# A change to a kernel

A Trainium2 kernel in raw Bass. Each change is traced through the code before it is run; then its result is given, and at the end why.

## The inputs

From the reference program:

~~~python
D_MODEL = 1024
BATCH = 1
SEQ = 512
DEPTH = 1
DEC_BATCH = 8
DEC_SEQ = 4
PAST_LEN = 4096
PAGE_SIZE = 128
MIX_WIDTH = 2 * D_MODEL
SSD_WIDTH = MIX_WIDTH // 2
SSD_HEAD_DIM = 64
SSD_HEADS = SSD_WIDTH // SSD_HEAD_DIM
SSD_GROUPS = 2
SSD_STATE = 64
SSD_CHUNK = 128
SSD_CONV_DIM = SSD_WIDTH + 2 * SSD_GROUPS * SSD_STATE
LRU_WIDTH = MIX_WIDTH - SSD_WIDTH
LRU_BLOCKS = 16
LRU_BLOCK_DIM = LRU_WIDTH // LRU_BLOCKS
LRU_C = 8.0
CONV_W = 4
IN_PROJ_DIM = SSD_WIDTH + SSD_CONV_DIM + SSD_HEADS + 2 * LRU_WIDTH
PEER_HEADS = 8
PEER_KEYS = 128
PEER_EXPERTS = PEER_KEYS * PEER_KEYS
PEER_TOPK = 16
PEER_QDIM = 256
PEER_HALF = PEER_QDIM // 2
PEER_BLOCK = 256
PLE_DIM = 256
EPS = 1e-6
kernel_name = 'hymba_ssd_rglru_peer_step'
~~~

The reference program's inputs, by name, type and shape:

~~~text
x_prompt: float32 [1, 512, 1024]
x_sample: float32 [8, 4, 1024]
state_ssd: float32 [1, 8, 16, 64, 64]
state_ssd_conv: float32 [1, 8, 3, 1280]
state_lru: float32 [1, 8, 1024]
state_lru_conv: float32 [1, 8, 3, 1024]
p_prompt: float32 [1, 1, 512, 256]
p_sample: float32 [1, 8, 4, 256]
norm_mix: float32 [1, 1024]
w_in: float32 [1, 1024, 4368]
conv_ssd_w: float32 [1, 4, 1280]
conv_ssd_b: float32 [1, 1280]
dt_bias: float32 [1, 16]
a_log: float32 [1, 16]
d_skip: float32 [1, 16]
norm_ssd: float32 [1, 1024]
conv_lru_w: float32 [1, 4, 1024]
conv_lru_b: float32 [1, 1024]
w_rgate: float32 [1, 16, 64, 64]
b_rgate: float32 [1, 1024]
w_igate: float32 [1, 16, 64, 64]
b_igate: float32 [1, 1024]
lru_lambda: float32 [1, 1024]
norm_lru: float32 [1, 1024]
w_out: float32 [1, 2048, 1024]
norm_ffn: float32 [1, 1024]
peer_wq: float32 [1, 1024, 2048]
peer_keys: float32 [1, 8, 2, 128, 128]
peer_u: float32 [1, 16384, 1024]
peer_v: float32 [1, 16384, 1024]
norm_ple_gate: float32 [1, 1024]
w_ple_gate: float32 [1, 1024, 1024]
w_ple_proj: float32 [1, 256, 1024]
norm_ple_out: float32 [1, 1024]
norm_final: float32 [1024]
~~~

## The kernel

This version passes the check below. Parts that the changes do not touch are left out, as marked.

~~~python
import concourse.bass as bass
from concourse import mybir
from contextlib import ExitStack
F32 = mybir.dt.float32
F32R = mybir.dt.float32r
BF16 = mybir.dt.bfloat16
U32 = mybir.dt.uint32
ALU = mybir.AluOpType
ACT = mybir.ActivationFunctionType
AX = mybir.AxisListType
ds = bass.ds
P = 128
D = 1024
ND = D // P
NP = 512
NB, LB = 8, 4
T = NP + NB * LB
HT = T // 2
CW = 4
NH, HD, NS, NG = 16, 64, 64, 2
HG = NH // NG
NC = NP // P
NXS = (D + 2 * NG * NS) // P
NXC = NXS + ND
PADP = CW - 1 + NP
PADT = PADP + NB * (CW - 1 + LB)
NCV = PADT - (CW - 1)
EPS = 1e-6
PH, PK, TK = 8, 128, 16
# ... lines 30 to 37 stand in the diff
NGB = DT // GTK
NU = DT // 4
NCD = 80
GCOL = NDB * 64 + TK
IDC = 160
XL0, GA0, ZZ0, XB0, OL0, OS0 = 1, 9, 17, 25, 35, 43
NW = OS0 + ND
# ... lines 45 to 50 left out
for _name, _n in [("norm_mix", ND), ("conv_w", CW * NXC), ("conv_b", NXC), ("norm_ssd", ND), ("b_r", ND),
# ... lines 52 to 68 left out
class Shared:
    def __init__(self, nc, ctx):
        self.nc, self.ctx, self.named = nc, ctx, {}
        base = (nc.sbuf_base + 63) // 64 * 64
        (self.h, self.ident, self.ones, self.par, self.epsc), self.free = plan(
            nc, base, ("h", [P, ND, T], F32), ("ident", [P, P], F32), ("ones", [P, P], F32),
            ("par", [P, NCOL], F32), ("epsc", [P, 1], F32))
        self.free = (self.free + 63) // 64 * 64
        self.PS = ctx.enter_context(nc.psum_tensor("PS", [P, 8, 512], F32))
# ... lines 78 to 81 left out
    def pair(self, s, m=P):
        return self.PS[0:m, 2 * s:2 * s + 2, 0:HT]
# ... lines 84 to 86 left out
    def norm_act(self, a, r, src, sq, rstd, ready=None, more=0):
        S = self.sem
        for k in range(ND):
            if r * ND + k >= 2:
                a.wait_ge(S("sq_free"), r * ND + k - 1)
            if ready:
                a.wait_ge(S(ready), more + k + 1)
            a.activation(sq[:, k % 2, :], src[:, k, :], ACT.Square).then_inc(S("sq_ready"), 1)
        a.wait_ge(S("sq_free"), (r + 1) * ND)
        if r >= 1:
            a.wait_ge(S("normed"), r * ND)
        a.activation(halves(rstd[:, :]), self.pair(3), ACT.Sqrt, scale=1.0 / D, bias=self.epsc[:, 0:1]
                     ).then_inc(S("root"), 1)
    def norm_pe(self, pe, r, sq):
        S = self.sem
        for k in range(ND):
            pe.wait_ge(S("sq_ready"), r * ND + k + 1)
            for q in range(2):
                m = pe.matmul(self.pair(3)[:, q, :], self.ones[:, :], sq[:, k % 2, q * HT:(q + 1) * HT],
                              start=(k == 0), stop=(k == ND - 1))
            m.then_inc(S("sq_free"), 1)
    def norm_dve(self, v, r, src, dst, g, rstd):
        S = self.sem
        v.wait_ge(S("root"), r + 1)
# ... lines 111 to 117 left out
        self.S, self.uw, self.vn = sh.sem, uw, vn
# ... lines 119 to 138 left out
def mixer(nc, sh, ring, x, wm, par, head, w_rg, w_ig, conv_in, s0, lru0, ssd_p, ssd_s, conv_o, lru_o):
    S, PS, pair, col = sh.sem, sh.PS, sh.pair, sh.col
    h, ident, ones, epsc, par_sb = sh.h, sh.ident, sh.ones, sh.epsc, sh.par
    SL = ND * T * 4
    def at(name, offset, shape, dt=F32):
        return nc.alloc_sbuf_tensor_at(name, shape, dt, offset=offset)
    def after(offset, size):
        return offset + (size + 63) // 64 * 64
    (xl, gg, sq, cin, cout, mask, mask2, TM, nacm, lv, lo_), A2 = plan(
        nc, sh.free, ("xl", [P, ND, T], F32), ("gg", [P, ND, T], F32), ("sq", [P, 2, T], F32),
        ("cin", [P, NXC, NB, CW - 1], F32), ("cout", [P, NXC, 27], F32), ("mask", [P, P], F32),
# ... lines 150 to 158 left out
    A6 = A5 + NXS * T * 4
    A7 = after(A6, 4 * PADT * 4)
# ... lines 161 to 165 left out
    xn = at("xn", A2 + SL, [P, ND, T])
    xhi = at("xhi", A2, [P, ND, T], F32R)
    xlo = at("xlo", A2 + SL, [P, ND, T], F32R)
    ylh = at("ylh", sh.free, [P, ND, T], F32R)
    yll = at("yll", sh.free + SL, [P, ND, T], F32R)
    ig = at("ig", AT, [P, ND, T])
    av = at("av", AT + SL, [P, 4, T])
    th = at("th", AT + SL + SL // 2, [P, 4, T])
    rg = at("rg", A5, [P, ND, T])
    dtw = at("dtw", A5, [NH, 6, T])
    smask = at("smask", A5 + 6 * T * 4, [NH, T])
    wr = at("wr", A4, [P, ND, P])
    wi = at("wi", A4 + 4096, [P, ND, P])
    dts, acs, eacs, wts = [at(nm, A4 + 8192 + q * T * 4, [NH, T]) for q, nm in
                           enumerate(("dts", "acs", "eacs", "wts"))]
    sz = at("sz", A4, [P, ND, T])
    xs = at("xs", A5, [P, NXS, T])
    xpad = at("xpad", A6, [P, 2, PADT])
    ctmp = at("ctmp", A6 + (2 * PADT * 4 + 31) // 32 * 32, [P, 2, PADT])
# ... lines 185 to 190 left out
    L = [at("L0", LA, [P, NH, P]), at("L1", LA + 8192, [P, NH, P]),
         at("L2", A2, [P, NH, P]), at("L3", A2 + 8192, [P, NH, P])]
    s0s = at("s0s", LA, [P, HG, NB, HD])
# ... lines 194 to 198 left out
    assert _ <= AT
    sq8 = at("sq8", A2, [P, ND, T])
    sq8l = at("sq8l", AT + SL, [P, ND, T])
# ... lines 202 to 207 stand in the diff
    eacd = nc.dram_tensor("eacd", [NC, NH, P], F32, kind="Internal").ap()
    acss = nc.dram_tensor("acss", [NH, 32], F32, kind="Internal").ap()
    eacss = nc.dram_tensor("eacss", [NH, 32], F32, kind="Internal").ap()
# ... lines 211 to 216 left out
    def sync(sp):
# ... lines 218 to 220 left out
            sp.dma_start(Wr[:, n % 2, :, :], wm[n, :, :, :]).then_inc(S("wf%d" % (n % 2)), 16)
        def spread(dst, src, parts, sem):
            sp.dma_start(dst, src.partition_broadcast(parts)).then_inc(S(sem), 16)
# ... lines 224 to 230 stand in the diff
        load(0)
        load(1)
# ... lines 233 to 235 left out
        for n in range(2, NW):
# ... lines 237 to 243 left out
            if n == 12:
                sp.wait_ge(S("spa"), 9)
                for dst, dss, src in ((acsd, acss, acs), (eacd, eacss, eacs)):
# ... lines 247 to 249 left out
            if n == 31:
                sp.wait_ge(S("root"), 2)
# ... lines 252 to 258 left out
                    spread(ces[g * 64:g * 64 + 64, :, :].rearrange("p j l -> p (j l)"),
                           eacss[g * HG:(g + 1) * HG, :].rearrange("j l -> (j l)"), 64, "abs")
# ... lines 261 to 273 stand in the diff
                sp.wait_ge(S("ymm"), 2)
                spread_e(3)
# ... lines 276 to 280 left out
        sp.wait_ge(S("mm"), OS0 + 5)
# ... lines 282 to 286 left out
    def pool(g):
        k = S("const")
        g.memset(ones[:, :], 1.0).then_inc(k, 1)
# ... lines 290 to 336 left out
        def tails(i):
            s = i % 2
            g.wait_ge(S("evac"), 3 * (i + 1))
            g.tensor_copy(cout[:, chan(i), 0:3], xpad[:, s, NP:PADP]).then_inc(S("cout_s"), 1)
            g.tensor_copy(cout[:, chan(i), 3:27].rearrange("p (b t) -> p b t", b=NB),
                          xpad[:, s, PADP:PADT].rearrange("p (b t) -> p b t", b=NB)[:, :, LB:LB + CW - 1]
                          ).then_inc(S("cout_s"), 1)
# ... lines 344 to 346 left out
        for i in range(NXC):
            tails(i)
            if i + 2 < NXC:
# ... lines 350 to 354 left out
        g.wait_ge(S("act_c"), 2 * NXC)
# ... lines 356 to 359 left out
    def tensor(pe):
        def pair_free(n):
# ... lines 362 to 364 left out
            elif i is not None:
# ... lines 366 to 370 left out
            elif n < OS0:
                pe.wait_ge(S("ole"), n - OL0 + 1)
            else:
                pe.wait_ge(S("ose"), 2 * (n - OS0 + 1))
        def tile(n):
            s = n % 2
            m = NH if n == 0 else P
            b_hi, b_lo = (xhi, xlo) if n < OL0 else (ylh, yll) if n < OS0 else (yh, yl)
# ... lines 379 to 381 left out
            for k in range(ND):
# ... lines 383 to 386 left out
                if n == OS0:
                    pe.wait_ge(S("sll"), ND + k + 1)
                for w_sb, x_sb, first, last in ((Whi, b_hi, k == 0, False), (Whi, b_lo, False, False),
                                                (Wlo, b_hi, False, k == ND - 1)):
                    for q in range(2):
                        r = pe.matmul(pair(s, m)[:, q, :], w_sb[:, s, k, 0:m], x_sb[:, k, q * HT:(q + 1) * HT],
                                      start=first, stop=last)
            r.then_inc(S("mm"), 1)
        def lru_gate(m):
            pe.wait_ge(S("act_c"), 2 * (m + 1))
# ... lines 397 to 399 left out
            for w_sb, b in ((wr, 2), (wi, 3)):
                for q in range(2):
                    r = pe.matmul(pair(b)[:, q, :], w_sb[:, m, :], xl[:, m, q * HT:(q + 1) * HT],
# ... lines 403 to 415 left out
        def sums(r, k, src):
            pe.wait_ge(S("sq_ready"), r * ND + k + 1)
            for q in range(2):
                m = pe.matmul(pair(3)[:, q, :], ones[:, :], src[:, q * HT:(q + 1) * HT],
                              start=(k == 0), stop=(k == ND - 1))
            m.then_inc(S("sq_free"), 1)
        def b_tokens():
            pe.wait_ge(S("act_c"), 2 * (ND + 1))
# ... lines 424 to 427 left out
        def cb():
            pe.wait_ge(S("act_c"), 2 * (ND + 2))
# ... lines 430 to 437 left out
        def sample_cb():
            pe.wait_ge(S("bcz"), 4)
            pe.wait_ge(S("root"), 2)
            pe.matmul(PS[0:64, 6, 0:32], BZ[:, :], xs[:, 9, NP:T], start=True, stop=True)
            pe.transpose(PS[0:64, 6, P:2 * P], BZ[:, :], ident[:, :]).then_inc(S("cbp"), 1)
        def xs_tokens(c):
            pe.wait_ge(S("act_c"), 2 * NXC)
# ... lines 445 to 460 left out
        def outputs(c):
# ... lines 462 to 469 left out
            for hd in range(NH):
# ... lines 471 to 474 left out
                if c >= 1:
                    r = slice(g * 64, g * 64 + 64)
                    m = pe.matmul(out, ST[r, (c - 1) % 2, j * HD:(j + 1) * HD], ce[r, c % 2, j, :],
# ... lines 478 to 516 left out
        sh.norm_pe(pe, 0, sq)
        for n in range(NW):
# ... lines 519 to 523 left out
            if n == 26:
                for k in range(ND):
                    sums(1, k, sq8l[:, k, :])
# ... lines 527 to 546 left out
            if OS0 <= n < OS0 + 4:
                sample_state(2 * (n - OS0))
                sample_state(2 * (n - OS0) + 1)
            if n == OS0:
                pe.wait_ge(S("sad"), 5)
# ... lines 552 to 564 stand in the diff
            a.wait_ge(S("wf%d" % s), 16 * (n // 2 + 1))
            if n >= 2:
                a.wait_ge(S("mm"), n - 1)
            a.copy(Whi[:, s, :, :], Wr[:, s, :, :]).then_inc(S("whi"), 1)
        def conv_in_(i, n):
# ... lines 570 to 573 left out
            if i >= 2:
                a.wait_ge(S("cv"), 3 * (i - 1))
                a.wait_ge(S("cout_s"), 2 * (i - 1))
            pr = PS[:, 2 * (n % 2):2 * (n % 2) + 2, :]
            a.copy(xpad[:, s, CW - 1:CW - 1 + HT], pr[:, 0, 0:HT]).then_inc(S("evac"), 1)
            a.copy(xpad[:, s, CW - 1 + HT:PADP], pr[:, 1, 0:NP - HT]).then_inc(S("evac"), 1)
            a.copy(xpad[:, s, PADP:PADT].rearrange("p (b t) -> p b t", b=NB)[:, :, CW - 1:],
                   pr[:, 1, NP - HT:HT].rearrange("p (b t) -> p b t", b=NB)).then_inc(S("evac"), 1)
            a.wait_ge(S("evac"), 3 * (i + 1))
            a.wait_ge(S("pad_prep"), i + 1)
            if i >= 2:
                a.wait_ge(S("act_c"), 2 * (i - 1))
            a.activation(ctmp[:, s, 0:NCV], xpad[:, s, 0:NCV], ACT.Identity, scale=col("conv_w", chan(i)),
                         bias=col("conv_b", chan(i))).then_inc(S("cv0"), 1)
        def conv_out(i):
# ... lines 589 to 594 left out
            a.activation(dst[:, 0:NP], ctmp[:, s, 0:NP], func).then_inc(S("act_c"), 1)
            a.activation(dst[:, NP:T].rearrange("p (b t) -> p b t", b=NB),
                         ctmp[:, s, PADP:PADT].rearrange("p (b t) -> p b t", b=NB)[:, :, 0:LB], func
                         ).then_inc(S("act_c"), 1)
        def sigmoids(m):
            a.wait_ge(S("rg_mm"), m + 1)
            a.activation(halves(rg[:, m, :]), pair(2), ACT.Sigmoid, bias=col("b_r", m)).then_inc(S("sig"), 1)
            a.activation(halves(ig[:, m, :]), pair(3), ACT.Sigmoid, bias=col("b_i", m)).then_inc(S("sig"), 1)
# ... lines 603 to 613 left out
        def root(m):
            a.wait_ge(S("l1ma"), 2 * (m + 1))
            a.activation(th[:, m % 4, :], th[:, m % 4, :], ACT.Sqrt).then_inc(S("lroot"), 1)
        def square(r, k, dst, src):
            a.activation(dst, src, ACT.Square).then_inc(S("sq_ready"), 1)
        def norm_root(r, dst):
            a.wait_ge(S("sq_free"), (r + 1) * ND)
            a.activation(halves(dst), pair(3), ACT.Sqrt, scale=1.0 / D, bias=epsc[:, 0:1]).then_inc(S("root"), 1)
# ... lines 622 to 628 left out
        for k in range(ND):
            a.wait_ge(S("x_in%d" % (k // 4)), 32)
            if k >= 2:
                a.wait_ge(S("sq_free"), k - 1)
            square(0, k, sq[:, k % 2, :], h[:, k, :])
# ... lines 634 to 639 left out
        for n in range(1, NW + 1):
            p = n - 1
            i = conv_of(p)
            if i is not None:
# ... lines 644 to 648 left out
            if GA0 <= p < ZZ0:
                a.wait_ge(S("mm"), p + 1)
                a.copy(halves(gg[:, p - GA0, :]), pair(p % 2)).then_inc(S("gze"), 1)
            if ZZ0 <= p < XB0:
# ... lines 653 to 656 left out
                a.copy(halves(sz[:, p - ZZ0, :]), pair(p % 2)).then_inc(S("gze"), 1)
# ... lines 658 to 688 left out
            if n == 16:
                a.preload_act_table(ACT.Sqrt)
                for m in range(4):
                    root(m)
                a.preload_act_table(ACT.Sigmoid)
            if n == 18:
                a.preload_act_table(ACT.Gelu_apprx_tanh)
                for q in range(2):
                    a.wait_ge(S("gze"), ND)
                    a.activation(gg[:, 4 * q:4 * q + 4, :], gg[:, 4 * q:4 * q + 4, :], ACT.Gelu_apprx_tanh
# ... lines 699 to 712 left out
            if n == 21:
                a.preload_act_table(ACT.Sqrt)
                for m in range(4, ND):
                    root(m)
# ... lines 717 to 758 left out
            if n == 42:
# ... lines 760 to 762 left out
                a.activation(sq8[:, :, NP:T], xs[:, 0:ND, NP:T], ACT.Square).then_inc(S("sq_ready"), ND)
# ... lines 764 to 768 left out
                    ring.hi(a, m)
            if n >= OS0 + 2:
# ... lines 771 to 780 stand in the diff
        w = S("spv")
        def lo(n):
# ... lines 783 to 786 left out
        def conv(i):
            s = i % 2
            v.wait_ge(S("cv0"), i + 1)
            for k in range(1, CW):
                if k > 1:
                    v.wait_ge(S("cv"), 3 * i + k - 1)
                v.scalar_tensor_tensor(out=ctmp[:, s, 0:NCV], in0=xpad[:, s, k:k + NCV],
                                       scalar=col("conv_w", k * NXC + chan(i)), in1=ctmp[:, s, 0:NCV],
                                       op0=ALU.mult, op1=ALU.add).then_inc(S("cv"), 1)
# ... lines 796 to 801 left out
        def one_minus(m):
# ... lines 803 to 807 left out
            v.scalar_tensor_tensor(out=th[:, q, :], in0=rg[:, m, :], scalar=1.0, in1=th[:, q, :], op0=ALU.add,
                                   op1=ALU.mult).then_inc(S("l1ma"), 1)
        def scan_in(m0):
# ... lines 811 to 818 left out
            v.tensor_tensor(ig[:, m0:m0 + 4, NP:T:LB], ig[:, m0:m0 + 4, NP:T:LB], lt[:, :, :], ALU.add
                            ).then_inc(u, 1)
            v.memset(av[:, :, NP:T:LB], 0.0).then_inc(u, 1)
        def scan(m):
            v.wait_ge(S("lsi"), m // 4 * 7 + 7)
            v.tensor_tensor_scan(out=rg[:, m, :], data0=av[:, m % 4, :], data1=ig[:, m, :], initial=0.0,
                                 op0=ALU.mult, op1=ALU.add).then_inc(S("scan"), 1)
# ... lines 826 to 859 left out
        def state_add(c):
# ... lines 861 to 865 left out
            else:
# ... lines 867 to 870 left out
                                ).then_inc(S("stu"), 1)
                v.wait_ge(S("stu"), 2 * c)
# ... lines 873 to 879 stand in the diff
                            xs[:, 9:10, chunk(c)].broadcast_to([P, HG, P]), ALU.mult).then_inc(S("cem"), 1)
        def y_add(c):
            v.wait_ge(S("ymm"), c + 1)
            v.wait_ge(S("szs"), 2)
            for b in range(2):
                for t in range(4 * b, 4 * b + 4):
                    m = v.scalar_tensor_tensor(out=xs[:, t, chunk(c)], in0=xs[:, t, chunk(c)], scalar=col("d_skip", t),
                                               in1=PS[:, 4 + b, (t % 4) * P:(t % 4 + 1) * P], op0=ALU.mult, op1=ALU.add)
# ... lines 888 to 892 left out
        def lru_add(d):
# ... lines 894 to 896 left out
            v.tensor_tensor(hs, hs, pair(n % 2), ALU.add).then_inc(S("ole"), 1)
        def ssd_add(d):
            n = OS0 + d
# ... lines 900 to 903 left out
            v.tensor_tensor(halves(tmp[:, :]), pair(n % 2), halves(rstdB[:, :]), ALU.mult).then_inc(S("ose"), 1)
            v.wait_ge(S("ose"), 2 * d + 1)
            v.wait_ge(S("ole"), d + 1)
            v.tensor_tensor(h[:, d, :], h[:, d, :], tmp[:, :], ALU.add).then_inc(S("ose"), 1)
        def recip(r, buf):
            v.wait_ge(S("root"), r + 1)
            v.reciprocal(buf, buf).then_inc(S("rst"), 1)
        def ssd_lo(k, part):
            t = slice(0, NP) if part == 0 else slice(NP, T)
            if part == 0:
                v.wait_ge(S("shl"), 2 * k + 2)
            else:
                v.wait_ge(S("shl"), 2 * ND + k + 1)
# ... lines 917 to 922 stand in the diff
                            ALU.add).then_inc(S("s0d"), 1)
        v.wait_ge(S("par_in"), 16)
# ... lines 925 to 934 left out
        for n in range(1, NW + 1):
            p = n - 1
            i = conv_of(p)
            if i is not None:
# ... lines 939 to 952 left out
            if OL0 <= p < OS0:
# ... lines 954 to 956 left out
            if n == 1:
                v.wait_ge(S("small_in"), 48)
                v.wait_ge(S("mm"), 1)
                v.tensor_scalar(halves(dts[:, :]), pair(0, NH), hv[:, 0:1], None, ALU.add).then_inc(S("dt_v"), 1)
            if n == 3:
                bufs = (lambda q: dtw[:, q, :], lambda q: lv[:, q, :])
                v.wait_ge(S("spa"), 5)
                for b in bufs:
                    v.tensor_scalar(b(1), b(0), 1.0, None, ALU.add).then_inc(w, 1)
# ... lines 966 to 979 left out
            if n == 5:
# ... lines 981 to 986 left out
                for b in bufs:
                    v.tensor_tensor(b(5), b(5), b(4), ALU.add).then_inc(w, 1)
# ... lines 989 to 991 left out
                v.scalar_tensor_tensor(out=dts[:, :], in0=dts[:, :], scalar=0.0, in1=dtw[:, 5, :], op0=ALU.max,
                                       op1=ALU.add).then_inc(w, 1)
                v.tensor_tensor(lv[:, 5, :], lv[:, 5, :], lv[:, 6, :], ALU.add).then_inc(w, 1)
# ... lines 995 to 999 left out
                v.tensor_tensor_scan(out=acs[:, :], data0=smask[:, :], data1=dtw[:, 4, :], initial=0.0, op0=ALU.mult,
                                     op1=ALU.add).then_inc(w, 1)
# ... lines 1002 to 1008 left out
            if n == 8:
# ... lines 1010 to 1013 left out
                for q, src in enumerate((acs, dts, wts)):
# ... lines 1015 to 1043 left out
            if n == 29:
                v.wait_ge(S("zc"), 3)
                v.wait_ge(S("act_c"), 2 * (ND + 2))
# ... lines 1047 to 1088 left out
            if n == 41:
# ... lines 1090 to 1098 left out
                v.tensor_tensor(t4, t4, PS[:, 4:6, 0:P].rearrange("p g (j l) -> p g j l", j=4), ALU.add
                                ).then_inc(S("sad"), 1)
            if n == 42:
                v.wait_ge(S("ymm"), NC + 2)
                v.wait_ge(S("sad"), 3)
                v.tensor_tensor(t4, t4, PS[:, 7, 0:256].rearrange("p (j g l) -> p g j l", j=4, g=NG), ALU.add
# ... lines 1105 to 1107 left out
                for part in range(2):
                    for k in range(ND):
                        ssd_lo(k, part)
# ... lines 1111 to 1117 left out
            if n == OS0 + 1:
                recip(2, rstdB[:, :])
                v.sem_inc(S("normed"), ND)
            if OS0 < n <= OS0 + 4:
                sample_add(2 * (n - OS0 - 1))
# ... lines 1123 to 1131 stand in the diff
    S, PS, pair, h, ident = sh.sem, sh.PS, sh.pair, sh.h, sh.ident
    def after_mixer(e):
        for name, n in (("mm", NW), ("ose", 2 * ND), ("out_s", 16 * 3), ("sp_out", 16), ("root", 4)):
            e.wait_ge(S(name), n)
    (gd, dots, coef, idxU, xtok, Xh, Xl), R0 = plan(
        nc, sh.free, ("gd", [P, IDC], F32), ("dots", [P, IDC], F32), ("coef", [P, IDC], F32), ("idxU", [P, IDC], U32),
# ... lines 1138 to 1162 left out
        ("Hh", [P, 2, 4, DT], F32R), ("Hl", [P, 2, 4, DT], F32R))
    Gq = [Gq0, nc.alloc_sbuf_tensor_at("Gq1", [P, NGB, 8 * GTK], F32, offset=sh.free + 4 * 640 + 4 * D + 4 * ND * T)]
    gates = nc.dram_tensor("gates", [NGB, P, PK, GTK], F32, kind="Internal").ap()
# ... lines 1166 to 1174 stand in the diff
    def u_of(m):
        return UITEM.index(m) if m in UITEM else None
    def head_at(n, at):
        return HEAD_AT.index(n - at) if n - at in HEAD_AT else None
    def units_upto(n):
# ... lines 1180 to 1186 stand in the diff
                return r0 + max(0, n - n0) * (r1 - r0) // (n1 - n0)
        return 2 * IDC
    def rows(n):
        return range(rows_upto(n - 1), rows_upto(n))
    def sync(sp):
# ... lines 1192 to 1209 left out
        for m in range(4, NALL + 8):
            n = m - 8
            if n >= 0 and u_of(n) is not None:
# ... lines 1213 to 1219 left out
            if m < NALL:
                ring.load(sp, m)
            if n == GEND:
# ... lines 1223 to 1227 left out
            g = m - 7 - VI
# ... lines 1229 to 1233 left out
    def pool(p):
# ... lines 1235 to 1242 left out
        for r in range(2 * IDC):
            if r % 80 == 0 and r < IDC:
                p.wait_ge(S("idx"), r // 80 + 1)
            need(p, "sdt", r - 3)
            p.indirect_dma_start(out=ug[:, r % 4, :], out_offset=None, in_=un if r < IDC else vn,
                                 in_offset=bass.IndirectOffsetOnAxis(ap=idxU[:, r % IDC:r % IDC + 1], axis=0)
                                 ).then_inc(S("gt%d" % (r % 4)), 16)
    def tensor(pe):
        pe.wait_ge(S("s0d"), 1 + NB)
        pe.wait_ge(S("keys_in"), 16)
        def q_item(m, i):
# ... lines 1254 to 1256 left out
            for k in range(ND):
# ... lines 1258 to 1260 left out
                for w_sb, x_sb, first, last in ((Rh, Xh, k == 0, False), (Rh, Xl, False, False),
                                                (Rl, Xh, False, k == ND - 1)):
                    for f in range(2):
                        r = pe.matmul(pair(1)[:, f, :], w_sb[:, q, w], x_sb[:, k, f * HT:(f + 1) * HT],
# ... lines 1265 to 1277 left out
        def v_item(m):
            q, g = m % 4, m - VI
# ... lines 1280 to 1291 left out
        def token_rows():
            pe.wait_ge(S("root"), 4)
# ... lines 1294 to 1314 left out
        def turns():
            pe.wait_ge(S("sx"), 2)
# ... lines 1317 to 1330 left out
        for n in range(NIT):
            if u_of(n) is None:
# ... lines 1333 to 1337 left out
            if head_at(n, 3) is not None:
                scores(head_at(n, 3))
            if n == TURN:
# ... lines 1341 to 1345 left out
        for n in range(NIT, NALL):
            if n == NALL - 1:
                pe.wait_ge(S("sdt"), 2 * IDC)
            v_item(n)
        pe.wait_ge(S("add"), 1)
# ... lines 1351 to 1353 left out
    def scalar(a):
        a.wait_ge(S("sq_free"), 4 * ND)
        a.activation(halves(rstd[:, :]), pair(3), ACT.Sqrt, scale=1.0 / D, bias=sh.epsc[:, 0:1]).then_inc(S("root"), 1)
        a.preload_act_table(ACT.Gelu_apprx_tanh)
        def q_out(n, i):
            a.wait_ge(S("wmm"), n + 1)
            need(a, "scm", i - 1)
            a.copy(halves(qT[:, i % 2, :]), pair(1)).then_inc(S("qev"), 1)
        def u_out(n, g):
            a.wait_ge(S("wmm"), n + 1)
            need(a, "as%d" % (g % 4), 16 * (g // 4))
            a.activation(Ab[:, g % 4, :], PS[:, g % 2, 0:DT], ACT.Gelu_apprx_tanh).then_inc(S("glu"), 1)
# ... lines 1366 to 1394 left out
                   PS[:, 2 + j % 2, :].rearrange("p (t i) -> p t i", t=4)).then_inc(S("gev"), 1)
        def h_hi(i):
            a.wait_ge(S("hfd"), i + 1)
            need(a, "wmm", VI + 4 * (i - 1) if i >= 2 else 0)
            a.copy(Hh[:, i % 2, :, :], Aq[:, i % 3, :, :]).then_inc(S("hhi"), 1)
        def exps(g):
            a.preload_act_table(ACT.Exp)
            a.wait_ge(S("smx"), g + 1)
            a.activation(tu[:, 4, :], tu[:, 4, :], ACT.Exp).then_inc(S("cf"), 1)
            a.preload_act_table(ACT.Gelu_apprx_tanh)
# ... lines 1405 to 1408 left out
        for n in range(NIT):
            if u_of(n) is None:
# ... lines 1411 to 1414 left out
            if n == 1:
                for s, dst in enumerate((xtok, xtokS)):
# ... lines 1417 to 1419 left out
            if head_at(n, 4) is not None:
                score_out(head_at(n, 4))
            if n in (LOOK[0] + 1, LOOK[1] + 1):
                exps(LOOK.index(n - 1))
            if n == TURN + 1:
                for b in range(NDB - 1):
                    turn_out(b)
            for j in units(n + 1):
                one_hot_act(j)
            for j in units(n):
                gate_out(j)
            if n == NIT - 1:
                h_hi(0)
        for n in range(NIT, NALL):
            if n + 4 < NALL:
                ring.hi(a, n + 4)
            g = n - VI
            if g % 4 == 1 and g // 4 + 1 < PK // 4:
                h_hi(g // 4 + 1)
            if rows_upto(n) >= IDC > rows_upto(n - 1):
                a.wait_ge(S("sdt"), IDC)
                a.activation(coef[:, :], dots[:, :], ACT.Gelu_apprx_tanh).then_inc(S("cf"), 1)
    def vector(v):
        v.wait_ge(S("root"), 4)
        v.reciprocal(rstd[:, :], rstd[:, :]).then_inc(S("rst"), 1)
        v.wait_ge(S("rst"), 4)
        def x_lo(k):
# ... lines 1447 to 1456 left out
        ntc = [0]
        def one():
            ntc[0] += 1
            return 1
        def topk(hd, part):
# ... lines 1462 to 1466 left out
            if part == 0:
# ... lines 1468 to 1470 left out
                v.wait_ge(tc, ntc[0])
                for b, c in sets:
                    v.max_index(i16[:, b, c, 0:8], m16[:, b, c, 0:8], src(b, c)).then_inc(tc, one())
            elif part == 1:
                for b, c in sets:
                    v.match_replace(tr[:, b, c, :], m16[:, b, c, 0:8], src(b, c), LOW).then_inc(tc, one())
            elif part == 2:
                v.wait_ge(tc, ntc[0])
                v.sem_inc(S("tkd"), 1)
                for b, c in sets:
                    v.max(m16[:, b, c, 8:16], tr[:, b, c, :]).then_inc(tc, one())
                v.wait_ge(tc, ntc[0])
                for b, c in sets:
                    v.max_index(i16[:, b, c, 8:16], m16[:, b, c, 8:16], tr[:, b, c, :]).then_inc(tc, one())
            elif part == 3:
                a_, b_ = m16[:, 0:nb, 0, :], m16[:, 0:nb, 1, :]
                v.tensor_tensor(cand[:, 0:nb, 0:16], a_[:, :, 0:1].broadcast_to([P, nb, 16]), b_, ALU.add).then_inc(tc, one())
                v.tensor_tensor(cand[:, 0:nb, 16:72].rearrange("p b (x y) -> p b x y", x=7),
                                    a_[:, :, 1:8].unsqueeze(3).broadcast_to([P, nb, 7, 8]),
                                    b_[:, :, 0:8].unsqueeze(2).broadcast_to([P, nb, 7, 8]), ALU.add).then_inc(tc, one())
                v.tensor_tensor(cand[:, 0:nb, 72:80], a_[:, :, 8:16], b_[:, :, 0:1].broadcast_to([P, nb, 8]),
                                    ALU.add).then_inc(tc, one())
                v.wait_ge(tc, ntc[0])
                for b in range(nb):
                    v.max(b16[:, b, 0:8], cand[:, b, :]).then_inc(tc, one())
                v.wait_ge(tc, ntc[0])
                for b in range(nb):
                    v.max_index(p16[:, b, 0:8], b16[:, b, 0:8], cand[:, b, :]).then_inc(tc, one())
            elif part == 4:
                for b in range(nb):
                    v.match_replace(crep[:, b, :], b16[:, b, 0:8], cand[:, b, :], LOW).then_inc(tc, one())
                v.wait_ge(tc, ntc[0])
                for b in range(nb):
                    v.max(b16[:, b, 8:16], crep[:, b, :]).then_inc(tc, one())
            else:
                v.wait_ge(tc, ntc[0])
                for b in range(nb):
                    v.max_index(p16[:, b, 8:16], b16[:, b, 8:16], crep[:, b, :]).then_inc(tc, one())
                v.wait_ge(tc, ntc[0])
# ... lines 1510 to 1519 left out
        def decode(g):
            v.wait_ge(tc, ntc[0])
# ... lines 1522 to 1526 left out
            v.wait_ge(tc, ntc[0])
            v.sem_inc(S("smx"), 1)
            v.tensor_scalar(tu_u[:, 0, :], pos[:, :], 3, None, ALU.logical_shift_right).then_inc(tc, one())
            v.tensor_scalar(tu_u[:, 1, :], pos[:, :], 7, None, ALU.bitwise_and).then_inc(tc, one())
            v.wait_ge(tc, ntc[0])
            v.tensor_copy(tu[:, 0:2, :], tu_u[:, :, :]).then_inc(tc, one())
            v.wait_ge(tc, ntc[0])
            t, u = tu[:, 0, :], tu[:, 1, :]
            v.scalar_tensor_tensor(out=tu[:, 2, :], in0=t, scalar=9.0, in1=u, op0=ALU.is_equal, op1=ALU.mult).then_inc(tc, one())
            v.tensor_scalar(tu[:, 3, :], t, -1.0, 0.0, ALU.add, ALU.max).then_inc(tc, one())
            v.wait_ge(tc, ntc[0])
            v.tensor_tensor(ab[:, 0, :], tu[:, 3, :], tu[:, 2, :], ALU.add).then_inc(tc, one())
            v.tensor_tensor(tu[:, 1, :], u, tu[:, 2, :], ALU.subtract).then_inc(tc, one())
            v.tensor_scalar(tu[:, 0, :], t, 1.0, 8.0, ALU.is_equal, ALU.mult).then_inc(tc, one())
            v.wait_ge(tc, ntc[0])
            v.tensor_tensor(ab[:, 1, :], tu[:, 0, :], tu[:, 1, :], ALU.add).then_inc(tc, one())
            v.wait_ge(tc, ntc[0])
        def tree(e, out):
            for m in (8, 4, 2):
                v.tensor_tensor(e[:, :, 0:m, :], e[:, :, 0:m, :], e[:, :, m:2 * m, :], ALU.add).then_inc(tc, one())
                v.wait_ge(tc, ntc[0])
            v.tensor_tensor(out, e[:, :, 0, :], e[:, :, 1, :], ALU.add).then_inc(tc, one())
        def lookup(g, b):
            v.wait_ge(tc, ntc[0])
            if b < NDB:
                v.tensor_tensor(E[:, :, :, :], ab[:, :, 64 * b:64 * b + 64].unsqueeze(2).broadcast_to([P, 2, TK, 64]),
                                    iotaX[:, :, :].unsqueeze(1).broadcast_to([P, 2, TK, 64]), ALU.is_equal).then_inc(tc, one())
                v.wait_ge(tc, ntc[0])
                e4 = E[:, :, :, :].rearrange("p q x (k h) -> p (q x) k h", h=4)
                v.tensor_tensor(e4, e4, itop[:, b, :, :, :].rearrange("p q x h -> p (q x) h").unsqueeze(2)
                                    .broadcast_to([P, 2 * TK, TK, 4]), ALU.mult).then_inc(tc, one())
                v.wait_ge(tc, ntc[0])
                tree(E, ij0[:, :, 0:64] if b == 0 else gs[:, b - 1, 0:2, 64 * g:64 * g + 64])
            else:
                e = E[:, :, :, 0:TK]
                v.tensor_tensor(e, ab[:, :, NDB * 64:].unsqueeze(2).broadcast_to([P, 2, TK, TK]),
                                    iotaX[:, :, 0:TK].unsqueeze(1).broadcast_to([P, 2, TK, TK]), ALU.is_equal).then_inc(tc, one())
                v.wait_ge(tc, ntc[0])
                v.tensor_tensor(e, e, itopS[:, :, :].unsqueeze(3).broadcast_to([P, 2, TK, TK]), ALU.mult).then_inc(tc, one())
                v.wait_ge(tc, ntc[0])
                tree(e, ij0[:, :, 64:80])
                v.wait_ge(tc, ntc[0])
                v.scalar_tensor_tensor(out=idxU[:, 80 * g:80 * g + 80], in0=ij0[:, 0, :], scalar=float(PK),
                                           in1=ij0[:, 1, :], op0=ALU.mult, op1=ALU.add).then_inc(tc, one())
        def softmax(g):
            v.wait_ge(S("cf"), g + 1)
            sm = tu[:, 4, :]
            v.tensor_reduce(gm[:, 0, 0:16].rearrange("p (b h) -> p b h", b=NDB),
                                std(sm).rearrange("p b k h -> p b h k"), AX.X, ALU.add).then_inc(tc, one())
            v.tensor_reduce(gm[:, 0, 16:17], sm[:, NDB * 64:], AX.X, ALU.add).then_inc(tc, one())
            v.wait_ge(tc, ntc[0])
            v.reciprocal(gm[:, 1, :], gm[:, 0, :]).then_inc(tc, one())
            v.wait_ge(tc, ntc[0])
            rc = gm[:, 1, 0:16].rearrange("p (b h) -> p b h", b=NDB).unsqueeze(2).broadcast_to([P, NDB, TK, 4])
            v.tensor_tensor(gs[:, :, 2, 64 * g:64 * g + 64].rearrange("p b (k h) -> p b k h", h=4),
                                std(sm)[:, 1:, :, :], rc[:, 1:, :, :], ALU.mult).then_inc(tc, one())
            v.tensor_tensor(gd[:, 80 * g:80 * g + 64].rearrange("p (k h) -> p k h", h=4),
                                sm[:, 0:64].rearrange("p (k h) -> p k h", h=4),
                                gm[:, 1, 0:4].unsqueeze(1).broadcast_to([P, TK, 4]), ALU.mult).then_inc(tc, one())
# ... lines 1586 to 1592 stand in the diff
                t = 4 * j + u
                m = v.tensor_scalar(Aoh[:, j % 4, u, :], iota[:, :], ijg[:, 0, t:t + 1],
                                    ijg[:, 2, t:t + 1], ALU.is_equal, ALU.mult)
# ... lines 1596 to 1612 left out
        def row(r):
            q, c = r % 4, r % IDC
            own = c % 80 < 64
            v.wait_ge(S("gt%d" % q), 16 * (r // 4 + 1))
            if r < IDC:
                v.tensor_tensor_reduce(ug[:, q, :], ug[:, q, :], (xtok if own else xtokS)[:, :], 1.0, 0.0, ALU.mult,
                                       ALU.add, dots[:, c:c + 1]).then_inc(S("sdt"), 1)
            else:
                y = yacc if own else yaccS
                v.wait_ge(S("sdt"), r)
                v.scalar_tensor_tensor(out=y[:, :], in0=ug[:, q, :], scalar=coef[:, c:c + 1],
                                       in1=y[:, :], op0=ALU.mult, op1=ALU.add).then_inc(S("sdt"), 1)
        v.wait_ge(S("cst"), 4)
# ... lines 1626 to 1644 stand in the diff
                v.tensor_copy(ug[:, 0, :].rearrange("p (k q t) -> p k q t", k=ND, q=4),
                              xf[:, :, NP:T].unsqueeze(2).broadcast_to([P, ND, 4, 32])).then_inc(S("x4"), 1)
            if n == 3:
                v.tensor_reduce(fold[:, :], ident[:, :].rearrange("p (q t) -> p t q", q=4), AX.X, ALU.add
# ... lines 1649 to 1657 left out
            g = n - VI
# ... lines 1659 to 1666 left out
            for r in rows(n):
                if r == IDC:
                    v.wait_ge(S("cf"), 3)
                    v.tensor_tensor(coef[:, :], coef[:, :], gd[:, :], ALU.mult).then_inc(S("cf"), 1)
                    v.wait_ge(S("cf"), 4)
                row(r)
        for d in range(ND):
            v.wait_ge(S("fin"), d + 1)
            v.tensor_tensor(h[:, d, 0:NP], h[:, d, 0:NP], PS[:, d, :], ALU.add).then_inc(S("add"), 1)
        v.wait_ge(S("fin"), ND + 1)
        v.tensor_tensor(h[:, :, NP:T], h[:, :, NP:T], PS[:, 0, 0:256].rearrange("p (k t) -> p k t", k=ND), ALU.add
                        ).then_inc(S("fo"), ND)
    return sync, pool, tensor, scalar, vector
def closing(nc, sh, pT, w_ple, y):
    S, pair, h = sh.sem, sh.pair, sh.h
    (hn, mv, pe_in, W, gbuf, sq, rstd), end = plan(
# ... lines 1683 to 1688 left out
    def need(e, name, i, by, k):
        e.wait_ge(S(name), k if i is None else i * by + k)
# ... lines 1691 to 1699 left out
    def products(pe, s, out, k0, n):
        for k in range(k0, k0 + n):
            pe.wait_ge(S("clo"), k - ND + 1 if k >= ND else KP + k + 1)
            for w_sb, x_sb, first, last in ((Whi, xhi, k == k0, False), (Whi, xlo, False, False),
                                            (Wlo, xhi, False, k == k0 + n - 1)):
                for q in range(2):
                    m = pe.matmul(out[:, q, :], w_sb[:, s, k, :], x_sb[:, k, q * HT:(q + 1) * HT],
# ... lines 1707 to 1725 left out
    def tensor(pe):
        sh.norm_pe(pe, 4, sq)
        with pe.Fori(0, ND // 2) as i:
            for s in range(2):
                pe.wait_ge(S("cwlo"), i * 2 + (s + 1))
                pe.wait_ge(S("plg"), i * 2 + (s + 1))
                products(pe, s, pair(s), 0, ND)
                pe.wait_ge(S("plp"), i * 2 + (s + 1))
                products(pe, s, pair(2 + s), ND, KP).then_inc(S("plm"), 1)
        pe.wait_ge(S("plp"), ND + 2)
        sh.norm_pe(pe, 5, sq)
        sh.norm_pe(pe, 6, sq)
    def scalar(a):
        a.wait_ge(S("fo"), ND)
        sh.norm_act(a, 4, h, sq, rstd)
        a.sem_inc(S("plg"), 2)
# ... lines 1742 to 1750 left out
        def gate(i, s, n):
            need(a, "plm", i, 2, n + 1)
            need(a, "plp", i, 2, n + 1)
            a.activation(halves(gbuf[:, s, :]), pair(s), ACT.Sigmoid).then_inc(S("plg"), 1)
# ... lines 1755 to 1760 left out
        sh.norm_act(a, 5, mv, sq, rstd, "plp", 2)
        sh.norm_act(a, 6, h, sq, rstd, "res")
    def vector(v):
        v.wait_ge(S("fo"), ND)
        sh.norm_dve(v, 4, h, hn, "norm_plg", rstd)
        v.sem_inc(S("plp"), 2)
        for s in range(2):
            split_lo(v, None, s, s)
        for n, k in enumerate([ND, ND + 1] + list(range(ND))):
# ... lines 1770 to 1772 left out
        def gated(i, s, n):
# ... lines 1774 to 1776 left out
            v.tensor_tensor(dst, halves(gbuf[:, s, :]), pair(2 + s), ALU.mult).then_inc(S("plp"), 1)
# ... lines 1778 to 1784 left out
        for k in range(ND):
            v.wait_ge(S("normed"), 5 * ND + k + 1)
            v.tensor_tensor(h[:, k, :], h[:, k, :], mv[:, k, :], ALU.add).then_inc(S("res"), 1)
# ... lines 1788 to 1885 left out
~~~

## The check

Each version is built for the chip and then run in the instruction-level simulator with its race detector on. The run must end, and the outputs must be finite and agree with the reference within bounds. A version can fail by a data race, a semaphore race, a deadlock, NaN or inf, wrong values, a read of memory that it has not written, or a refusal by the build. The simulator fills memory that was never written with NaN and refuses most reads of bytes that still belong to an earlier tile.

## Change 1, to the kernel above

~~~diff
--- before.py
+++ after.py
@@ -30,8 +30,8 @@
 NDB = NC
 DT = NP - P
 NIT = 2 * PH + PK
-HEAD_AT = [0, 6, 12, 18, 34, 40, 46, 52]
-LOOK = [29, 63]
+HEAD_AT = [0, 4, 8, 12, 24, 28, 32, 36]
+LOOK = [21, 45]
 QITEM = [n + 2 * s for n in HEAD_AT for s in range(2)]
 UITEM = [m for m in range(NIT) if m not in QITEM]
 GTK = 32
@@ -202,6 +202,7 @@
     ce = at("ce", A6, [P, 2, HG, P])
     tmp = at("tmp", A6, [P, T])
     rstdB = at("rstdB", A6 + 2 * T * 4, [P, T])
+    sqa = at("sqa", A6 + T * 4, [P, T])
     yh = at("yh", A4, [P, ND, T], F32R)
     yl = at("yl", A5, [P, ND, T], F32R)
     acsd = nc.dram_tensor("acsd", [NC, NH, P], F32, kind="Internal").ap()
@@ -224,7 +225,7 @@
         def spread_e(c):
             for g in range(NG):
                 spread(ce[g * 64:g * 64 + 64, c % 2, :, :].rearrange("p j l -> p (j l)"),
-                       eacd[c, g * HG:(g + 1) * HG, :].rearrange("j l -> (j l)"), 64, "ce%d" % (c // 3))
+                       eacd[c, g * HG:(g + 1) * HG, :].rearrange("j l -> (j l)"), 64, "ce%d" % (c // 2))
         for q in range(4):
             sp.dma_start(h[:, 2 * q:2 * q + 2, :], x[:, 2 * q:2 * q + 2, :]).then_inc(S("x_in%d" % (q // 2)), 16)
         sp.dma_start(par_sb[:, :], par).then_inc(S("par_in"), 16)
@@ -261,13 +262,13 @@
                 sp.wait_ge(S("loo"), 4)
                 sp.dma_start(lru_o, lo_[:, :, :]).then_inc(S("out_s"), 16)
             if n == 38:
+                sp.wait_ge(S("act_c"), 2 * NXC)
+                sp.wait_ge(S("cout_s"), 2 * NXC)
+                spread_e(1)
                 sp.wait_ge(S("mm"), OL0)
                 for c in range(2, 4):
                     spread(L[c][:, :, :].rearrange("p h l -> p (h l)"), acsd[c, :, :].rearrange("h l -> (h l)"), P,
                            "ab%d" % (c // 2))
-                sp.wait_ge(S("act_c"), 2 * NXC)
-                sp.wait_ge(S("cout_s"), 2 * NXC)
-                spread_e(1)
                 spread_e(2)
                 sp.dma_start(conv_o, cout[:, :, :]).then_inc(S("out_s"), 16)
             if n == 41:
@@ -552,13 +553,15 @@
                 pe.wait_ge(S("shl"), 3 * ND)
                 for k in range(ND):
                     sums(2, k, sq8[:, k, :])
-            if n >= OS0 + 2:
-                d = n - OS0 - 2
-                if d == 0:
-                    pe.wait_ge(S("root"), 3)
-                sums(3, d, sq[:, d % 2, :])
-        for d in range(ND - 2, ND):
-            sums(3, d, sq[:, d % 2, :])
+        pe.wait_ge(S("root"), 3)
+        pe.wait_ge(S("sqa"), ND - 2)
+        for q in range(2):
+            m = pe.matmul(pair(3)[:, q, :], ones[:, :], sqa[:, q * HT:(q + 1) * HT], start=True, stop=False)
+        pe.wait_ge(S("sq_ready"), 4 * ND)
+        for q in range(2):
+            m = pe.matmul(pair(3)[:, q, :], ones[:, :], sq[:, (ND - 1) % 2, q * HT:(q + 1) * HT], start=False,
+                          stop=True)
+        m.then_inc(S("sq_free"), ND)
     def scalar(a):
         def hi(n):
             s = n % 2
@@ -771,10 +774,10 @@
                 d = n - OS0 - 2
                 a.wait_ge(S("ose"), 2 * (d + 1))
                 if d >= 2:
-                    a.wait_ge(S("sq_free"), 3 * ND + d - 1)
+                    a.wait_ge(S("sqa"), max(1, d - 2))
                 square(3, d, sq[:, d % 2, :], h[:, d, :])
         a.wait_ge(S("ose"), 2 * ND)
-        a.wait_ge(S("sq_free"), 4 * ND - 2)
+        a.wait_ge(S("sqa"), ND - 3)
         square(3, ND - 1, sq[:, (ND - 1) % 2, :], h[:, ND - 1, :])
         ring.hi(a, 3)
     def vector(v):
@@ -873,7 +876,7 @@
                 v.wait_ge(S("stm"), c + 1)
                 v.tensor_tensor(st(c), s3, new, ALU.add).then_inc(S("stu"), 1)
         def carry(c):
-            v.wait_ge(S("ce%d" % (c // 3)), 64 if c < 3 else 32)
+            v.wait_ge(S("ce%d" % (c // 2)), 32 if c < 3 else 64)
             v.tensor_copy(dec[:, c, :], ce[:, c % 2, :, P - 1:P].rearrange("p j a -> p (j a)")).then_inc(S("cem"), 1)
             v.wait_ge(S("cem"), 2 * c - 1)
             v.tensor_tensor(ce[:, c % 2, :, :], ce[:, c % 2, :, :],
@@ -917,6 +920,12 @@
                 v.wait_ge(S("sq_ready"), 3 * ND)
             v.scalar_tensor_tensor(out=yl[:, k, t], in0=xs[:, k, t], scalar=col("norm_ssd", k),
                                    in1=yh[:, k, t].bitcast(F32), op0=ALU.mult, op1=ALU.subtract).then_inc(S("sll"), 1)
+        def square_add(d):
+            v.wait_ge(S("sq_ready"), 3 * ND + d + 1)
+            if d >= 2:
+                v.wait_ge(S("sqa"), d - 1)
+            v.tensor_tensor(sqa[:, :], sq[:, 0, :] if d == 1 else sqa[:, :], sq[:, d % 2, :], ALU.add
+                            ).then_inc(S("sqa"), 1)
         def sample_add(b):
             v.wait_ge(S("stm"), NC + b + 1)
             v.tensor_tensor(s0s[:, :, b, :], s0s[:, :, b, :], PS[:, 4 + b % 2, :].rearrange("p (j d) -> p j d", j=HG),
@@ -1123,9 +1132,12 @@
                 sample_add(2 * (n - OS0 - 1) + 1)
             if n >= OS0 + 1:
                 ssd_add(n - OS0 - 1)
+                if n >= OS0 + 4:
+                    square_add(n - OS0 - 3)
             if n == NW - 1:
                 for m in range(3):
                     ring.lo(v, m)
+        square_add(ND - 2)
         ring.lo(v, 3)
     return sync, pool, tensor, scalar, vector
 def experts(nc, sh, ring, keys, vn, un):
@@ -1166,9 +1178,9 @@
     acts = nc.dram_tensor("acts", [PK, P, DT], F32, kind="Internal").ap()
     VI = NIT
     NALL = NIT + PK
-    TURN = 77
-    G0 = 79
-    GEND = 139
+    TURN = 55
+    G0 = 57
+    GEND = 131
     def need(e, name, v):
         if v > 0:
             e.wait_ge(S(name), v)
@@ -1180,7 +1192,7 @@
         return min(NU, max(0, (NU * (n - G0 + 1) + GEND - G0) // (GEND - G0 + 1)))
     def units(n):
         return range(units_upto(n - 1), units_upto(n))
-    ROWS = [(46, 0), (78, 36), (VI - 1, 146), (NALL - 5, 2 * IDC)]
+    ROWS = [(26, 0), (55, 20), (GEND, 152), (VI - 1, 178), (NALL - 5, 2 * IDC)]
     def rows_upto(n):
         for (n0, r0), (n1, r1) in zip(ROWS, ROWS[1:]):
             if n <= n1:
@@ -1586,7 +1598,6 @@
             v.tensor_scalar(gd[:, 80 * g + 64:80 * g + 80], sm[:, NDB * 64:], gm[:, 1, 16:17], None, ALU.mult).then_inc(tc, one())
             v.wait_ge(tc, ntc[0])
             v.sem_inc(S("idx"), 1)
-            v.sem_inc(S("sx"), 1)
         def one_hot_a(j):
             need(v, "gmm", j - 3)
             for u in range(3):
@@ -1626,19 +1637,24 @@
         for n in range(NALL):
             if n + 4 < NALL:
                 ring.lo(v, n + 4)
-            for part in range(6):
-                if head_at(n, 5 + part) is not None:
-                    topk(head_at(n, 5 + part), part)
+            for part, at in enumerate((5, 5, 6, 7, 7, 8)):
+                if head_at(n, at) is not None:
+                    topk(head_at(n, at), part)
             for g in range(2):
                 step = n - LOOK[g]
                 if step == 0:
                     decode(g)
-                if 1 <= step < 9 and step % 2 == 1:
-                    lookup(g, step // 2)
-                if step == 8:
+                if step == 1:
+                    lookup(g, 0)
+                if step == 2:
                     lookup(g, NDB)
+                if step == 3:
+                    softmax(g)
+                if 4 <= step < 9 and step % 2 == 0:
+                    lookup(g, step // 2 - 1)
                 if step == 9:
-                    softmax(g)
+                    v.wait_ge(tc, ntc[0])
+                    v.sem_inc(S("sx"), 1)
             if n == 0:
                 v.wait_ge(S("out_s"), 16 * 3)
                 v.wait_ge(S("normed"), 4 * ND)
~~~

### Trace

**Step 1. Inventory of the hunks.**
- `HEAD_AT`, `LOOK`: positions of the 16 query items, the score and top-k stages, and the two lookups.
- `sqa` at `A6 + T*4`: a new [P, T] fp32 buffer.
- `spread_e`, `carry`: semaphore names become `ce%d % (c // 2)` and the wait values change. `spread_e(1)` moves ahead of the `mm` wait.
- PE round 3 of the norm: eight `sums` become two accumulated pairs of matmuls, on `sqa` and on `sq[:, 1]`, with one increment of `ND` on `sq_free`.
- ScalarE: slot waits on `sq` move from `sq_free` to `sqa`.
- VectorE: `square_add` is added, called for d = 1..5 in the loop and for 6 after it.
- `TURN`, `G0`, `GEND`, `ROWS`: schedule of turns, gate units and expert rows.
- `softmax` loses its `sx` increment. The top-k parts are packed into fewer items, and softmax moves to step 3.

**Step 2. Space of `sqa`.** T = 544, so one row is 2176 bytes. `tmp` covers A6..A6+2176, `sqa` A6+2176..A6+4352, and `rstdB` starts at A6+4352. The three do not touch. The old tenant is `ce`, read by the chunk outputs. VectorE waits `ymm >= NC + 2` at n = 42, and the first `square_add` comes at n = 47. Before `ce`, `xpad` held these bytes; other tenants may be in left-out lines.

**Step 3. Do the `sq` slots stay safe?** OS0 = 43 and NW = 51. ScalarE squares d = 0..6 at n = 45..51, and d = 7 after the loop. `square_add(n - OS0 - 3)` runs d = 1..5 at n = 47..51, then d = 6.
- d = 2 overwrites slot 0, read by add 1; its wait is `sqa >= 1`.
- d = 3 overwrites slot 1, also read by add 1; its wait is 1.
- d = 6 overwrites square 4, read by add 4; its wait is 4.
- d = 7 overwrites square 5, read by add 5; its wait is ND - 3 = 5.

Each add waits `sq_ready >= 24 + d + 1` for its square and `sqa >= d - 1` for the earlier sum, which closes the same-engine read after write that the Trainium skill's VectorE page warns of.

**Step 4. Sum and counts.** PE waits `sqa >= 6`, which is squares 0..6, then `sq_ready >= 32`, which is square 7. The first pair has `start=True`, the second `stop=True`, each q in its own bank of `pair(3)`. `root >= 3` protects the previous read of those banks. `sq_free` goes from 24 to 32, what `sq_free >= 4 * ND` in experts needs. The operands are fp32 SBUF at partition 0, which is legal.

**Step 5. Can the new waits form a cycle?** ScalarE at n = 47 waits for add 1, issued by VectorE at n = 47 after `ssd_add(3)`, which needs tile 46. The wait on a later square is for an add of the preceding item: d = 4 at n = 49 needs add 2 from n = 48. Square 1, which add 1 needs, was issued by ScalarE at n = 46. No cycle shows in the printed lines.

**Step 6. `ce` semaphores.** `spread_e` gives 32 each. ce0 now holds c = 1, and `carry(1)` waits 32. ce1 holds c = 2 and 3, and `carry(2)` waits 32, `carry(3)` 64. Can increments of `spread_e(3)` meet the wait of `carry(2)`? SP issues it after `ymm >= 2`, so outputs(1) is finished. That `carry(2)` or the landing of `spread_e(2)` precedes outputs(1) would be set in left-out PE and VectorE loop lines. This remains an open, possible semaphore race. Under the Trainium skill's DMA page, two DMAs in flight on one semaphore can satisfy an intermediate wait early.

**Step 7. The move of `spread_e(1)`.** It still follows `act_c >= 2 * NXC` and `cout_s >= 2 * NXC`, so `xpad` and `ctmp` have been read before A6 is overwritten. The `mm >= OL0` wait still precedes the L spreads.

**Step 8. Head and top-k positions.** QITEM is 0,2,...,14 and 24,26,...,38: sixteen distinct items. For head start h, parts run at h+5, 5, 6, 7, 7, 8, and the next head begins at h+9. Part 1 reads `m16`, which was waited for before `max_index`; part 4 reads `b16`, likewise waited for. The last first-half head ends at 12+8 = 20 before LOOK 21, and the last head at 44 before 45.

The first lookup's step 8 is n = 29, and head 4 starts top-k at 24+5 = 29, an overlap that was absent before (lookup ended at 38, top-k began at 39). Whether `E` shares bytes with `tr` is decided in left-out plan lines, so this is left undecided.

**Step 9. Lookup order.** Steps 1, 2, 3 are b = 0, the index block, and softmax; steps 4, 6, 8 give b = 1, 2, 3; step 9 waits `ntc` and increments `sx`. `exps` runs on ScalarE at LOOK+1, before softmax at +3. `idx` is raised after an `ntc` wait that covers `idxU`. `sx` reaches 2 at n = 54, ahead of TURN = 55.

**Step 10. The rows schedule.** NIT = VI = 16 + 128 = 144, and IDC = 160. The new `ROWS` has (131, 152), then (143, 178), then (NALL - 5, 320), NALL - 5 being 267.
- rows_upto(134) = 152 + 3*26//12 = 152 + 6 = 158.
- rows_upto(135) = 152 + 4*26//12 = 152 + 8 = 160.
- rows_upto(136) = 152 + 130//12 = 162.

So VectorE processes rows 160 and 161 at n = 136. At `r == IDC` it executes `v.wait_ge(S("cf"), 3)`.

**Step 11. Who raises `cf` to 3?** `exps(0)` and `exps(1)` give 2. The third increment is ScalarE's `a.activation(coef..., dots..., Gelu_apprx_tanh).then_inc(S("cf"), 1)`, guarded by `if rows_upto(n) >= IDC > rows_upto(n - 1)`. That guard stands inside `for n in range(NIT, NALL)`, so its first n is 144.
- n = 144 compares 160 > rows_upto(143) = 178, which is false.
- Every later n has a larger rows_upto(n - 1), so it is false as well.

With the old points (143, 146) and (267, 320) the crossing fell beyond 144, so the guard fired. Now it falls at 135, outside the loop.

Could the first ScalarE loop hold another copy? Its left-out lines 1411-1414 follow `if u_of(n) is None:` and have to hold the calls of `q_out` and `u_out` and the ring work of the item. Lines 1417-1419 are inside `if n == 1`. The diff adds nothing to ScalarE in experts.

**Step 12. Consequence.** VectorE stops at n = 136 with `cf` at 2. `ring.lo` for n + 4 = 141 and later items never follows, so PE stops at the weights. ScalarE then waits for `wmm`. Pool stops after its lead over `sdt`. Nothing releases the wait.

**Step 13. Weighing.** The missing `cf` increment holds on every schedule. The `ce1` sharing and the possible `E` overlap depend on unseen lines and are only possible. The norm rewrite closes. The forecast is a hang in the experts phase, with VectorE waiting for `cf >= 3`.

Verdict before the run: it deadlocks (chance of passing: 4 in 100).

### Result

The version deadlocked.

~~~text
DeadlockException: Deadlock detected!
simulate(): machine quiescent with 6 timeline(s) still parked — deadlock:
  Core 0: DVE waits for an instruction of its own.
  The program has branches, so an instruction said to be still to come may never run.
  Core 0: DVE is stuck at I-20564 (TensorTensor, kernel.py:1686): cf (Sem231) is 2 and must be >= 3. DVE I-20564 (TensorTensor, kernel.py:1686) would add 1, but DVE is stuck at it.
  Core 0: PL is stuck at I-2515 (RegisterMove, just before kernel.py:1259): sdt (Sem169) is 160 and must be >= 161. DVE I-20568 (TensorScalarPtr, kernel.py:1634) would add 1, but comes 2 instructions after I-20564, where DVE is stuck; 159 more instructions would add to it.
  Core 0: SP is stuck at I-1068 (DMACopy, kernel.py:127): rlo (Sem134) is 141 and must be >= 142. DVE I-20573 (TensorTensor, kernel.py:137) would add 1, but comes 5 instructions after I-20564, where DVE is stuck; 130 more instructions would add to it.
  Core 0: PE is stuck at I-11105 (EventSemaphore, just before kernel.py:1286): rlo (Sem134) is 141 and must be >= 142. DVE I-20573 (TensorTensor, kernel.py:137) would add 1, but comes 5 instructions after I-20564, where DVE is stuck; 130 more instructions would add to it.
  Core 0: ACT is stuck at I-17231 (EventSemaphore, just before kernel.py:1377): wmm (Sem148) is 141 and must be >= 142. PE I-11129 (Matmult, kernel.py:1288) would add 1, but comes 24 instructions after I-11105, where PE is stuck; 130 more instructions would add to it.
~~~

## Trying a fix

Step 11 found it: DVE parks at `cf` 2 of 3, because `(VI - 1, 178)` puts the `IDC` crossing at n = 135, before ScalarE's guarded loop starts at `NIT` = 144. A repair must keep `rows_upto(VI - 1)` below `IDC`. Copying the guard earlier would start `yacc` rows before `NIT`, where left-out initialisation and reuse are unproved.

~~~diff
--- before.py
+++ after.py
@@ -1193,5 +1193,5 @@
     def units(n):
         return range(units_upto(n - 1), units_upto(n))
-    ROWS = [(26, 0), (55, 20), (GEND, 152), (VI - 1, 178), (NALL - 5, 2 * IDC)]
+    ROWS = [(26, 0), (55, 20), (GEND, 152), (VI - 1, IDC - 6), (NALL - 5, 2 * IDC)]
     def rows_upto(n):
         for (n0, r0), (n1, r1) in zip(ROWS, ROWS[1:]):
~~~

`rows_upto(143)` becomes 154, `rows_upto(147)` 159, `rows_upto(148)` 160. ScalarE's guard fires once, at n = 148, after its `ring.hi`; VectorE reaches row 160 at n = 149. The last row still falls at n = 267, and the 152 early rows by `GEND` stay. Row 160 comes five items earlier than before the change, so a left-out `yacc` initialisation could matter. The items past the deadlock also remain untested risks. Chance of passing: 77 in 100.

The patched version passed the check.

The pass confirms that VectorE gets past `if r == IDC:`; the patched version was not run on a chip. The patch cures the fault. It gives up 24 expert rows before `NIT`: 154, not 178. The try's "A repair must keep `rows_upto(VI - 1)` below `IDC`" is too strong: the same guarded Gelu at the end of ScalarE's first loop is another place. The patched run executed row 160 at n = 149, five items earlier than before the change, and the check found no fault in `yacc` there.

## Why change 1 failed

A wait for a count passes only once enough increments have been made, and none of those can be one that comes after the wait itself. Here both sides derive their item from `ROWS`, but VectorE's `row` calls run over all of `range(NALL)`, while ScalarE's test of the crossing runs only over `range(NIT, NALL)`. Before the change `(VI - 1, 146)` put the crossing at n = 153, inside both ranges.

A chip would hang too (not run); the Trainium skill's hang page lists unsatisfiable semaphore waits as a cause.

The trace in hindsight. The forecast was right. Steps 10 and 11 decided it and hold.

Step 11 leaned on left-out ScalarE lines for there being no other increment; the message confirms that none came. The patched version keeps the `ce1` sharing of step 6 and the lookup and top-k positions of step 8, and the check reports no fault at either. That pass does not show which left-out lines order or separate them.

To carry over. When a schedule table such as `ROWS` is retuned, recompute the item at which each threshold is crossed, and check that every engine whose guard tests that crossing has it inside a loop range that includes the item.
